# A change to a kernel

A Trainium2 kernel in raw Bass. Each change is traced through the code before it is run; then its result is given, and at the end why.

## The inputs

From the reference program:

~~~python
D_MODEL = 1024
BATCH = 1
SEQ = 256
DEPTH = 1
ATT_HEADS = 8
ATT_KV_HEADS = 2
ATT_HEAD_DIM = 64
ATT_GROUP = ATT_HEADS // ATT_KV_HEADS
WINDOW = 128
BLOCK = 128
ML_HEADS = 4
ML_HEAD_DIM = 128
ML_CHUNK = 64
CONV_WIDTH = 4
MEM_LEN = 256
X_HEADS = 4
X_HEAD_DIM = 128
N_GROUPS = 4
EXPERTS_PER_GROUP = 8
N_EXPERTS = N_GROUPS * EXPERTS_PER_GROUP
TOP_K = 2
D_EXPERT = 512
MOE_BLOCK = 128
EPS = 1e-6
ATT_Q = ATT_HEADS * ATT_HEAD_DIM
ATT_KV = ATT_KV_HEADS * ATT_HEAD_DIM
ML_W = ML_HEADS * ML_HEAD_DIM
MIX_WIDTH = ATT_Q + ML_W
IN_SPLITS = [ATT_Q, ATT_KV, ATT_KV, 2 * ML_W, ML_W, ML_W, 2 * ML_HEADS]
IN_COLS = sum(IN_SPLITS)
IN_OFFSETS = [int(v) for v in np.cumsum(IN_SPLITS)[:-1]]
DEPTH_2 = 2
N_MIXERS = 4
D_FF = 2816
REL_BUCKETS = 32
REL_MAX_DIST = 2048
REL_HEADS = 8
A_HEADS = 8
A_HEAD_DIM = D_MODEL // A_HEADS
IDX_HEADS = 8
IDX_DIM = 64
TOPK_MAX = 256
Q_BLOCK = 128
A_IN = 3 * D_MODEL + IDX_HEADS * IDX_DIM + IDX_DIM + IDX_HEADS
B_CHUNK = 128
B_GROUPS = 8
def setup_inputs(seed=0):
    out = dict(first_inputs(seed))
    for name, value in second_inputs(seed + 1).items():
        if name != "x":
            out[name + "_2"] = value
    return out
def setup_inputs(seed=0):
    import zlib
    import numpy as np
    out = dict(_drawn_inputs(seed))
    spreads = {}
    factors = {'norm_cross': 8.0,
     'norm_mem': 4.162,
     'b_router_group': 16.131,
     'b_router_expert': 4.452,
     'b_b_in_2': 4.06,
     'b_ln_g_2': 3.416,
     'b_ln_b_2': 8.0,
     'norm_ffn': 3.106,
     'b_b_sp_2': 3.334}
    for name, (base, spread) in spreads.items():
        noise = np.random.default_rng([zlib.crc32(name.encode()), seed]).standard_normal(out[name].shape)
        drawn = base * np.exp(spread * noise) if base else spread * noise
        out[name] = __import__('jax').numpy.asarray(drawn.astype(out[name].dtype))
    for name, factor in factors.items():
        out[name] = (out[name] * factor).astype(out[name].dtype)
    return out
~~~

## The kernel

This version passes the check below. Parts that the changes do not touch are left out, as marked.

~~~python
import itertools
import numpy as np
import concourse.bass as bass
from concourse import mybir
from contextlib import ExitStack
F32 = mybir.dt.float32
F32R = mybir.dt.float32r
I32 = mybir.dt.int32
ALU = mybir.AluOpType
ACT = mybir.ActivationFunctionType
AX = mybir.AxisListType
NEG = -1.0e30
# ... lines 13 to 27 left out
T = range(2)
# ... lines 29 to 61 left out
    def up(self, name):
        assert name not in self.now, name
        self.n += self.step
        self.now[name] = self.n
        return self.sem, self.step
    def at(self, name):
        assert not self.known or name in self.known, name
        return self.sem, self.known.get(name, self.step)
# ... lines 70 to 147 left out
    parts, at = weight_parts()
# ... lines 149 to 156 left out
    buffer, left, after, extra = {}, {}, {}, {}
# ... lines 158 to 164 left out
        after[j] = None
# ... lines 166 to 180 left out
    at, oldest = {}, list(OPEN)
# ... lines 182 to 186 left out
    return at, sorted(RINGS, key=lambda p: (oldest.index(RINGS[p]), p))
# ... lines 188 to 192 left out
class Kernel:
    def __init__(self, nc, ctx, a, out, counts):
# ... lines 195 to 203 left out
        self.w_hi, self.w_lo, self.w_used = make("w_hi"), make("w_lo"), make("w_used")
        self.d = {n: make("d_" + n, 16) for n in LANDINGS}
        self.parts, self.at = weight_parts()
# ... lines 207 to 222 left out
        self.buffer, self.left, self.after, self.extra = split_plan(split, self.at["a_out"])
        for x in range(SPLIT):
            self.left[f0 + x] = max(i for i in self.expert if place[i] in SPLITS)
        at = self.place
# ... lines 227 to 233 left out
        self.XT = (at("XTh", 15912, 8, 256, dtype=F32R), at("XTl", 17960, 8, 256, dtype=F32R))
        self.wh = at("wh", 20008, SPLIT, PART, dtype=F32R)
        self.wl = at("wl", 26152, SPLIT, PART, dtype=F32R)
        self.PS = ctx.enter_context(nc.psum_tensor("PS", [128, 4096], F32))
# ... lines 238 to 242 left out
        self.late, self.places, self.before, self.slot = late, late[:, 0:256], late[:, 256:288], late[:, 288:296]
# ... lines 244 to 299 left out
        self.rt, self.both = here("rt", 6080, 2, 36), here("both", 5248, 2, 32, dtype=F32R)
# ... lines 301 to 325 left out
        self.hs = here("hs", 0, 4, 256)
# ... lines 327 to 363 left out
    def bank(self, b, n=512, o=0):
# ... lines 365 to 394 left out
        both = (self.wh[:, b, :], self.wl[:, b, :]) if b < SPLIT else self.more_a
# ... lines 396 to 414 left out
def fill_places(sp, k, some):
    for place, h in some:
        i = k.at["moe"] + OPEN.index(place)
        for ready in opened(k, place, h):
            sp.wait_ge(*ready)
# ... lines 420 to 424 left out
def load_part(sp, k, i):
# ... lines 426 to 430 left out
        both = k.a["wt"][k.part_at[i]:k.part_at[i + 2]].rearrange("(p n) -> p n", p=128)
# ... lines 432 to 435 left out
    if i in k.expert:
        if j == k.at["gate", 0][0]:
            for q in T:
                o = slice(1024 * q, 1024 * q + 1024)
# ... lines 440 to 463 left out
def split_hi(s, k, i):
# ... lines 465 to 469 left out
    s.activation(k.pieces(i)[0], k.raw(i), ACT.Copy).then_inc(*k.w_hi.up(i))
def split_lo(v, k, i):
    if i is None:
        return
    v.wait_ge(*k.w_hi.at(i))
    h, l = k.pieces(i)
    v.tensor_tensor(l, k.raw(i), h.bitcast(F32), ALU.subtract).then_inc(*k.w_lo.up(i))
HALVES = (slice(0, 1024), slice(1024, 2048))
def split_half_hi(s, k, i):
    s.wait_ge(*k.landing(i).at(i))
    s.activation(k.pieces(i)[0][:, HALVES[1]], k.raw(i)[:, HALVES[1]], ACT.Copy).then_inc(*k.w_hi.up(i))
def split_half_lo(v, k, i):
    h, l = [y[:, HALVES[1]] for y in k.pieces(i)]
    v.wait_ge(*k.w_hi.at(i))
    v.tensor_tensor(l, k.raw(i)[:, HALVES[1]], h.bitcast(F32), ALU.subtract).then_inc(*k.w_lo.up(i))
def quarter(x):
    return slice(512 * x, 512 * x + 512)
def quarter_name(i, x):
    return i if x == 3 else f"quarter{i}.{x}"
def split_quarter_hi(s, k, i, x):
    s.wait_ge(*(k.landing(i).at(i) if x > 1 else k.d[f"half{i}"].at(i)))
    s.activation(k.pieces(i)[0][:, quarter(x)], k.raw(i)[:, quarter(x)], ACT.Copy).then_inc(
        *k.w_hi.up(quarter_name(i, x)))
def split_quarter_lo(v, k, i, x):
    h, l = [y[:, quarter(x)] for y in k.pieces(i)]
    v.wait_ge(*k.w_hi.at(quarter_name(i, x)))
    v.tensor_tensor(l, k.raw(i)[:, quarter(x)], h.bitcast(F32), ALU.subtract).then_inc(
# ... lines 497 to 524 left out
def enter_gain(v, k, m, t, nn, ready, landed=None, gain=None, xg=None, x=None):
    if (t, nn) == (0, 0):
        v.wait_ge(*(k.d["gain"].at(m.name) if landed is None else landed))
    v.wait_ge(*ready)
# ... lines 529 to 531 left out
def enter_high(s, k, m, t, h, xt=None, halves=T):
    for nn in halves:
        s.wait_ge(*m.pe.at(f"xt{t}.{nn}"))
        s.activation((k.XT if xt is None else xt)[0][:, 4 * nn:4 * nn + 4, 128 * t:128 * t + 128],
                     k.bank(entry_bank(h, t, nn)).rearrange("p (k i) -> p k i", k=4), ACT.Copy).then_inc(
            *m.s.up(f"xh{t}.{nn}"))
def enter_scalar(s, k, m, t, h, ready, xg=None):
    enter_high(s, k, m, t, h)
    enter_squares(s, k, m, t, ready, xg)
# ... lines 541 to 548 left out
def plain_copy(s, k, t, nn):
    s.wait_ge(*k.moe.pe.at(f"xt{t}.{nn}"))
    s.activation(k.xcol[nn][:, :, 128 * t:128 * t + 128],
                 k.bank(nn).rearrange("p (k i) -> p k i", k=4), ACT.Copy).then_inc(*k.moe.s.up(f"xc{t}.{nn}"))
# ... lines 553 to 555 left out
def half_squares(s, k, nn):
    o = slice(512 * nn, 512 * nn + 512)
# ... lines 558 to 560 left out
def residual_in(s, k, t, nn):
    s.wait_ge(*k.cross.v.at(f"xx{t}.{nn}"))
    s.activation(k.bank(4 + 2 * t + nn), k.X[:, t, 512 * nn:512 * nn + 512], ACT.Copy).then_inc(
        *k.moe.s.up(f"xp{t}.{nn}"))
def enter_squares(s, k, m, t, ready, xg=None):
    s.wait_ge(*ready)
    s.activation((k.xg_ if xg is None else xg)[:, t, :], k.X[:, t, :], ACT.Square,
                 accum_out=k.ss[:, t:t + 1]).then_inc(*m.s.up(f"sq{t}"))
def enter_low(v, k, m, t, h, xt=None, halves=T):
    for nn in halves:
        hi, lo = [x[:, 4 * nn:4 * nn + 4, 128 * t:128 * t + 128] for x in (k.XT if xt is None else xt)]
        v.wait_ge(*m.s.at(f"xh{t}.{nn}"))
        v.tensor_tensor(lo, k.bank(entry_bank(h, t, nn)).rearrange("p (k i) -> p k i", k=4), hi.bitcast(F32),
                        ALU.subtract).then_inc(*m.v.up(f"xl{t}.{nn}"))
# ... lines 575 to 661 left out
def rows_part(pe, k, i, xt, p, nparts, jobs, more=None):
    pe.wait_ge(*k.w_lo.at(i))
    w = k.weights(i)
    for b, t, c0, c1 in jobs:
        for j in range(4):
            kk = 4 * p + j
            edge = kk == 0, kk == 4 * nparts - 1
            if t is None:
                mm = cols_of(pe, k, b, xt, kk, w, j, c0, c1, *edge)
            else:
                mm = rows_of(pe, k.bank(b, c1 - c0), xt, kk, t, w, j, c0, c1, *edge)
    if more is None:
        mm.then_inc(*k.w_used.up(i))
    elif more:
        mm.then_inc(*more)
# ... lines 677 to 698 left out
        pe.matmul(k.bank(b, 128), lhsT=left, rhs=right, start=True, stop=True)
def first_tensor(pe, k):
    m, PS, bank, XT, MT, M = k.first, k.PS, k.bank, k.XT, k.MT, k.memory
# ... lines 702 to 745 left out
    rows_part(pe, k, i + 2, XT, 0, 2, C_JOBS)
    enter_tensor(pe, k, M, 0, MEM_BANKS, k.memg)
    rows_part(pe, k, i + 3, XT, 1, 2, C_JOBS)
# ... lines 749 to 773 left out
    def values(t):
        for h in range(8):
            kv = 64 * (h // 4)
            for j in range(t + 1):
                mm = pe.matmul(bank(6, 64, 64 * h), lhsT=k.pT[:, (t + 1) * h + j, :], rhs=k.va[:, j, kv:kv + 64],
                               start=j == 0, stop=j == t)
        mm.then_inc(*m.pe.up(f"av{t}"))
# ... lines 781 to 798 left out
    values(0)
# ... lines 800 to 807 left out
    values(1)
# ... lines 809 to 826 left out
    rows_part(pe, k, i + 10, XT, 0, 2, rows[0:1], ())
# ... lines 828 to 830 left out
    rows_part(pe, k, i + 10, XT, 0, 2, rows[1:2])
    decay(1)
    forget(0)
    rows_part(pe, k, i + 11, XT, 1, 2, rows[0:1], m.pe.up("og0"))
# ... lines 835 to 837 left out
    rows_part(pe, k, i + 11, XT, 1, 2, rows[1:2])
    pe.wait_ge(*m.s.at("th0"))
    rows_part(pe, k, i + 12, MT, 0, 2, rows[0:1], ())
    pe.wait_ge(*m.s.at("th1"))
    rows_part(pe, k, i + 12, MT, 0, 2, rows[1:2])
# ... lines 843 to 851 left out
    rows_part(pe, k, i + 13, MT, 1, 2, rows)
# ... lines 853 to 972 left out
    pe.wait_ge(*c.v.at("ol0"))
# ... lines 974 to 996 left out
def first_vector(v, k):
    m, PS, bank, XT, M, c = k.first, k.PS, k.bank, k.XT, k.memory, k.cross
# ... lines 999 to 1066 left out
    v.tensor_tensor(lf3, lf3, ga3, ALU.subtract).then_inc(*m.v.up("lf"))
# ... lines 1068 to 1177 left out
    for t in T:
        h, l = [x[:, 0:4, 128 * t:128 * t + 128] for x in XT]
        v.wait_ge(*m.s.at(f"ah{t}"))
        v.tensor_tensor(l, bank(2 + t).rearrange("p (k i) -> p k i", k=4), h.bitcast(F32), ALU.subtract).then_inc(
# ... lines 1182 to 1200 left out
    for t in T:
        h, l = [x[:, 4:8, 128 * t:128 * t + 128] for x in XT]
        v.wait_ge(*m.s.at(f"hh{t}"))
        v.tensor_tensor(l, bank(2 + t).rearrange("p (k i) -> p k i", k=4), h.bitcast(F32), ALU.subtract).then_inc(
# ... lines 1205 to 1239 left out
    def low(t):
        h, l = [x[:, 0:4, 128 * t:128 * t + 128] for x in XT]
        v.wait_ge(*c.s.at(f"oh{t}"))
        v.tensor_tensor(l, bank(t).rearrange("p (h s) -> p h s", h=4), h.bitcast(F32), ALU.subtract).then_inc(
            *c.v.up(f"ol{t}"))
# ... lines 1245 to 1254 left out
    low(0)
# ... lines 1256 to 1261 left out
    low(1)
# ... lines 1263 to 1269 left out
def first_scalar(s, k):
    m, PS, bank, a, XT, M, c = k.first, k.PS, k.bank, k.a, k.XT, k.memory, k.cross
# ... lines 1272 to 1289 left out
    s.activation(k.frow, PS[0:8, 3072:3584], ACT.Copy).then_inc(*m.s.up("frow"))
    split_hi(s, k, k.after[i + 1])
    for t in T:
        s.wait_ge(*m.g.at(f"rs{t}"))
        s.wait_ge(*k.w_used.at(i + 1))
        s.activation(k.vm[:, t, :], bank(4 + t), ACT.Copy, scale=k.rstd[:, t:t + 1]).then_inc(*m.s.up(f"vm{t}"))
# ... lines 1296 to 1318 left out
    def turned(t, b, n0):
        s.wait_ge(*m.pe.at(f"pt{t}.{n0}"))
        s.activation(k.pT[:, n0:n0 + 8, :].rearrange("p a b -> p (a b)"), PS[:, 512 * b:512 * b + 1024],
                     ACT.Copy).then_inc(*m.s.up(f"pT{t}.{n0}"))
# ... lines 1323 to 1332 left out
    s.activation(k.crow, PS[0:4, 3584:3840], ACT.Copy).then_inc(*m.s.up("crow"))
# ... lines 1334 to 1353 left out
    for n in range(3):
        s.wait_ge(*m.pe.at(f"st{n}"))
        s.activation(k.pT[:, 4 * n:4 * n + 4, :].rearrange("p a b -> p (a b)"), bank(TURNED[n]), ACT.Copy).then_inc(
            *m.s.up(f"sT{n}"))
    s.wait_ge(*M.g.at("rs1"))
    for t in T:
        s.activation(k.vc[:, t, :], bank(2 + t), ACT.Copy, scale=k.rstdm[:, t:t + 1]).then_inc(*m.s.up(f"vc{t}"))
    split_hi(s, k, k.after[i + 13])
    split_hi(s, k, k.after[i + 14])
    for t in T:
        s.wait_ge(*m.pe.at(f"at{t}"))
        s.activation(XT[0][:, 0:4, 128 * t:128 * t + 128], bank(2 + t).rearrange("p (k i) -> p k i", k=4),
                     ACT.Copy).then_inc(*m.s.up(f"ah{t}"))
# ... lines 1367 to 1375 left out
    for t in T:
        s.wait_ge(*m.pe.at(f"ht{t}"))
        s.activation(XT[0][:, 4:8, 128 * t:128 * t + 128], bank(2 + t).rearrange("p (k i) -> p k i", k=4),
                     ACT.Copy).then_inc(*m.s.up(f"hh{t}"))
# ... lines 1380 to 1386 left out
    def row(t):
        s.wait_ge(*(k.w_used.at(i + 1) if t else c.pe.at("q0")))
        s.activation(k.qrow[:, t, :], bank(t), ACT.Copy).then_inc(*c.s.up(f"q{t}"))
# ... lines 1390 to 1392 left out
    s.activation(k.upper_r, k.upper, ACT.Copy).then_inc(*k.moe.s.up("upper"))
    row(1)
    s.wait_ge(*c.pe.at("qt1"))
    s.activation(k.qcT[:, :, 128:256], bank(5).rearrange("p (h s) -> p h s", h=4), ACT.Copy).then_inc(*c.s.up("qt1"))
# ... lines 1397 to 1403 left out
    def high(t):
        s.wait_ge(*c.pe.at(f"o{t}"))
        s.activation(XT[0][:, 0:4, 128 * t:128 * t + 128], bank(t).rearrange("p (h s) -> p h s", h=4),
                     ACT.Copy).then_inc(*c.s.up(f"oh{t}"))
    exp_pair(0, 0)
    exp_pair(0, 1)
    for x in T:
        s.wait_ge(*c.pe.at(("ph0", "pt0")[x]))
        s.activation(k.pcT[:, 0, 4 * x:4 * x + 4].rearrange("p a b -> p (a b)"), bank(2 + x), ACT.Copy).then_inc(
            *c.s.up(f"pT0.{x}"))
    exp_pair(1, 0)
    high(0)
    exp_pair(1, 1)
    s.wait_ge(*c.pe.at("pt1"))
    s.activation(k.pcT[:, 1].rearrange("p a b -> p (a b)"), PS[:, 3072:4096], ACT.Copy).then_inc(*c.s.up("pT1"))
    high(1)
# ... lines 1420 to 1485 left out
    m, bank = k.moe, k.bank
# ... lines 1487 to 1563 left out
def chunk_product(pe, k, i, n, b, left, first, final):
    for x in T:
        o = slice(64 * x, 64 * x + 64)
# ... lines 1567 to 1589 left out
    m, bank = k.moe, k.bank
# ... lines 1591 to 1694 left out
def moe_vector(v, k):
    m, bank = k.moe, k.bank
# ... lines 1697 to 1721 left out
        v.tensor_scalar(k.both[:, t], hit[:, t], NEVER, None, ALU.is_gt).then_inc(*m.v.up("both" + p))
# ... lines 1723 to 1728 left out
    def parted(t):
# ... lines 1730 to 1735 left out
        v.tensor_tensor(o12[:, 1, t], k.both[:, t].bitcast(F32), o12[:, 0, t], ALU.subtract).then_inc(*m.v.up(f"o2.{t}"))
# ... lines 1737 to 1760 left out
    v.tensor_tensor(k.gx, k.rt[:, :, 0:4], groups[:, :, 0:1].broadcast_to([128, 2, 4]), ALU.subtract).then_inc(
        *m.v.up("gx"))
    v.tensor_tensor(st[:, 2:4], best[:, :, 1], best[:, :, 0], ALU.subtract).then_inc(*m.v.up("ed"))
# ... lines 1764 to 1783 left out
def slots_ranks(v, k, m, ready, ranks, out, p=""):
    v.wait_ge(*ready)
# ... lines 1786 to 1793 left out
def seats_first(s, k, j):
    s.wait_ge(*k.moe.pe.at(f"xt{j}.0g"))
    for x in range(4):
        one = s.activation(k.xgT[j % 2][:, x, :], k.bank(2, 128, 128 * x), ACT.Copy, scale=k.col("ffn", x))
    one.then_inc(*k.moe.s.up(f"xc{j}.0g"))
def seats_zero(s, k):
    s.wait_ge(*k.moe.pe.at("xt0.1g"))
    for x in range(4):
        one = s.activation(k.xgT[0][:, 4 + x, :], k.bank(3, 128, 128 * x), ACT.Copy, scale=k.col("ffn", 4 + x))
# ... lines 1803 to 1818 left out
def experts_vector(v, k):
    m, bank = k.moe, k.bank
# ... lines 1821 to 1826 left out
    def low(j, nn):
        o = slice(512 * nn, 512 * nn + 512)
        v.wait_ge(*m.s.at(f"yh{j}.{nn}"))
        v.scalar_tensor_tensor(k.y[1][:, o], bank(2 + nn), k.gseat[:, j:j + 1], k.y[0][:, o].bitcast(F32), ALU.mult,
                               ALU.subtract).then_inc(*m.v.up(f"yl{j}.{nn}"))
# ... lines 1832 to 1837 left out
    for j in PAIRS:
        places(j)
        if j:
            low(j - 1, 0)
# ... lines 1842 to 1847 left out
            low(j - 1, 1)
# ... lines 1849 to 1858 left out
    def entered(t, nn):
        o = slice(512 * nn, 512 * nn + 512)
# ... lines 1861 to 1863 left out
    def split_low(x):
        h, l = [y[:, HALVES[x]] for y in k.pieces(a)]
        v.wait_ge(*k.w_hi.at(a if x else "f0"))
        v.tensor_tensor(l, k.raw(a)[:, HALVES[x]], h.bitcast(F32), ALU.subtract).then_inc(*k.w_lo.up(a if x else "f0"))
    split_low(0)
    low(15, 0)
# ... lines 1870 to 1873 left out
    low(15, 1)
# ... lines 1875 to 1898 left out
    m, PS = k.moe, k.PS
# ... lines 1900 to 1913 left out
def experts_scalar(s, k):
    m, bank = k.moe, k.bank
    s.wait_ge(*m.v.at("gseat"))
    def high(j, nn):
        s.wait_ge(*k.w_used.at(k.at["down", j][nn]))
        if j:
            s.wait_ge(*m.pe.at(f"c{j - 1}"))
        s.activation(k.y[0][:, 512 * nn:512 * nn + 512], bank(2 + nn), ACT.Copy,
                     scale=k.gseat[:, j:j + 1]).then_inc(*m.s.up(f"yh{j}.{nn}"))
    def turned(j):
# ... lines 1924 to 1926 left out
        s.activation(k.hT_.rearrange("p k i -> p (k i)"), bank(1), ACT.Copy).then_inc(*m.s.up(f"hc{j}"))
    for j in PAIRS:
        if j:
            turned(j - 1)
        if j == 15:
            s.wait_ge(*k.w_used.at(max(i for i in k.expert if k.lands[i] == "uc")))
            for nn in T:
                s.wait_ge(*m.pe.at(f"fin{4 * nn}"))
                s.activation(k.gfin[:, 512 * nn:512 * nn + 512], bank(2 + nn), ACT.Copy).then_inc(*m.s.up(f"fin{4 * nn}"))
# ... lines 1936 to 1938 left out
        s.activation(k.sg, bank(0), ACT.Silu, scale=k.rseat[:, j:j + 1]).then_inc(*m.s.up(f"si{j}"))
        if j:
            high(j - 1, 0)
            high(j - 1, 1)
# ... lines 1943 to 1945 left out
    def residual(t, nn):
        s.wait_ge(*f.v.at(f"xg{t}.{nn}"))
        s.activation(k.X[:, t, 512 * nn:512 * nn + 512], bank(4 + 2 * t + nn), ACT.Copy).then_inc(*m.s.up(f"x{t}.{nn}"))
    def split_high(x):
        s.wait_ge(*(k.landing(a) if x else k.d["halff"]).at(a))
        s.activation(k.pieces(a)[0][:, HALVES[x]], k.raw(a)[:, HALVES[x]], ACT.Copy).then_inc(
# ... lines 1952 to 1955 left out
    high(15, 0)
# ... lines 1957 to 1960 left out
    high(15, 1)
# ... lines 1962 to 1976 left out
    m, bank = k.rest, k.bank
# ... lines 1978 to 2022 left out
    m, bank = k.rest, k.bank
# ... lines 2024 to 2059 left out
def rest_scalar(s, k):
    m = k.rest
    for t in T:
        s.wait_ge(*m.v.at(f"xg{t}"))
        s.activation(k.xsm[:, t, :], k.xsm[:, t, :], ACT.Copy, scale=k.rstd[:, t:t + 1]).then_inc(*m.s.up(f"xn{t}"))
# ... lines 2065 to 2152 left out
def ffn_tensor(pe, k, m, i, h, nxt):
# ... lines 2154 to 2162 left out
    for c in range(1, 11):
# ... lines 2164 to 2169 left out
        rows_part(pe, k, i + 2 * c, k.XT, 0, 2, jobs)
# ... lines 2171 to 2173 left out
        rows_part(pe, k, i + 2 * c + 1, k.XT, 1, 2, jobs)
# ... lines 2175 to 2184 left out
def ffn_vector(v, k, m, i, h, nxt):
    def turn(c, b):
        for t in T:
            hi, lo = [x[:, 2 * c:2 * c + 2, 128 * t:128 * t + 128] for x in k.hT]
            v.wait_ge(*m.s.at(f"th{c}.{t}"))
            v.tensor_tensor(lo, k.bank(b[t], 256).rearrange("p (k i) -> p k i", k=2), hi.bitcast(F32),
                            ALU.subtract).then_inc(*m.v.up(f"tl{c}.{t}"))
    for c in range(11):
# ... lines 2193 to 2196 left out
        for t in T:
            slot = 2 * (c % 2) + t
            v.wait_ge(*m.s.at(f"si{c}.{t}"))
            v.scalar_tensor_tensor(k.hr[:, slot, :], k.bank(k.gate_bank(m, h, c, t), 256, 256), k.rstd[:, t:t + 1],
                                   k.hs[:, slot, :], ALU.mult, ALU.mult).then_inc(*m.v.up(f"pr{c}.{t}"))
# ... lines 2202 to 2207 left out
def ffn_scalar(s, k, m, i, h, nxt, factor):
    def turn(c, b):
        for t in T:
            s.wait_ge(*m.pe.at(f"ht{c}.{t}"))
            s.activation(k.hT[0][:, 2 * c:2 * c + 2, 128 * t:128 * t + 128],
                         k.bank(b[t], 256).rearrange("p (k i) -> p k i", k=2), ACT.Copy).then_inc(
                *m.s.up(f"th{c}.{t}"))
    for c in range(11):
# ... lines 2216 to 2222 left out
        for t in T:
            if c >= 2:
                s.wait_ge(*m.v.at(f"pr{c - 2}.{t}"))
            s.activation(k.hs[:, 2 * (c % 2) + t, :], k.bank(k.gate_bank(m, h, c, t), 256), ACT.Silu,
# ... lines 2227 to 2245 left out
A_HEADS = ((slice(0, 8),), (slice(0, 4), slice(4, 8)))
# ... lines 2247 to 2257 left out
            mm.then_inc(*k.w_used.up(i + p))
        elif p:
            mm.then_inc(*m.pe.up(f"{name}.{c}"))
def a_tensor(pe, k, nxt):
    m, PS, XT, bank = k.A, k.PS, k.XT, k.bank
    i = k.at["a_in"]
    first_rows(pe, k, m, i, 4)
    a_columns(pe, k, i + 2, 0, "qi", None)
    pe.wait_ge(*m.v.at("diag"))
    for t in T:
        mm = pe.matmul(bank(3, 128, 128 * t), lhsT=k.ones, rhs=k.diag[:, t, :], start=True, stop=True)
    mm.then_inc(*m.pe.up("rb"))
    a_columns(pe, k, i + 2, 1, "qi", None)
    pe.wait_ge(*k.w_lo.at(i + 4))
    for kk in range(8):
        mm = cols_of(pe, k, 2, XT, kk, k.weights(i + 4), kk, 0, 72, kk == 0, kk == 7)
    mm.then_inc(*k.w_used.up(i + 4))
    def index(b, t, n0, n1):
        for n in range(n0, n1):
            h = head_at(n)
            lo = 64 * (h % 2)
            mm = pe.matmul(PS[:, 512 * b + A_W[t] * (n - n0):512 * b + A_W[t] * (n - n0 + 1)],
                           lhsT=k.qi[lo:lo + 64, h // 2, 128 * t:128 * t + 128],
                           rhs=(k.ki2 if lo else k.ki)[lo:lo + 64, 0:A_W[t]], start=True, stop=True)
        mm.then_inc(*m.pe.up(f"ix{t}.{n0}"))
    i += 5
    a_columns(pe, k, i, 0, "q0", "qi")
    pe.wait_ge(*m.v.at("rb"))
    pe.wait_ge(*m.v.at("ki"))
    for t in T:
        mm = pe.transpose(bank(3, 8, 8 * t), k.ki[64:72, 128 * t:128 * t + 128], k.ident[64:72, 64:72])
    mm.then_inc(*m.pe.up("wi"))
    pe.wait_ge(*m.v.at("va1"))
    pe.wait_ge(*k.d["ki"].at("ki"))
    index(0, 0, 0, 8)
    a_columns(pe, k, i, 1, "q0", "qi")
    pe.wait_ge(*m.s.at("re0.0"))
    index(0, 1, 0, 4)
    a_columns(pe, k, i + 2, 0, "q1", "q0")
    pe.wait_ge(*m.v.at("wi"))
    index(2, 1, 4, 8)
    a_columns(pe, k, i + 2, 1, "q1", "q0")
    for p in T:
        a_columns(pe, k, i + 4, p, "k0", "q1")
    for p in T:
        a_columns(pe, k, i + 6, p, "k1", "k0")
    def scores(t):
        n = 512 // A_W[t]
        pe.wait_ge(*m.s.at("ident"))
        pe.wait_ge(*m.v.at(f"mask{t}"))
        for b in range(8 // n):
            pe.matmul(bank(4 * t + b).rearrange("p (h s) -> p h s", h=n), lhsT=k.ident_r,
                      rhs=k.mk[t].unsqueeze(1).broadcast_to([128, n, A_W[t]]), start=True, stop=False)
            for h in range(n * b, n * b + n):
                mm = pe.matmul(PS[:, 2048 * t + A_W[t] * h:2048 * t + A_W[t] * (h + 1)],
                               lhsT=k.qA[:, h, 128 * t:128 * t + 128], rhs=k.kA[:, h, 0:A_W[t]], start=False,
                               stop=h == n * b + n - 1)
            if t and b % 2:
                mm.then_inc(*m.pe.up(f"sc1.{b // 2}"))
        if t == 0:
            mm.then_inc(*m.pe.up("sc0.0"))
    def turn(t, b, n0):
        for n in range(n0, n0 + 8):
            h, j = (n, 0) if t == 0 else (n // 2, n % 2)
            mm = pe.transpose(PS[:, 512 * b + 128 * (n - n0):512 * b + 128 * (n - n0 + 1)],
                              k.La[t][:, h, 128 * j:128 * j + 128], k.ident)
        mm.then_inc(*m.pe.up(f"pt{t}.{n0}"))
    def values(t, b, h0, h1):
        for h in range(h0, h1):
            for j in range(t + 1):
                n = (t + 1) * h + j
                mm = pe.matmul(PS[:, 512 * b + 128 * h:512 * b + 128 * h + 128],
                               lhsT=k.vA[:, j, 128 * h:128 * h + 128], rhs=k.pa[t][:, 128 * n:128 * n + 128],
                               start=j == 0, stop=j == t)
        return mm
    pe.wait_ge(*m.v.at("k1.3"))
    pe.wait_ge(*m.s.at("re1.0"))
    scores(0)
    pe.wait_ge(*m.s.at("re1.4"))
    rows_part(pe, k, i + 8, XT, 0, 2, [(2 + t, t, 0, 512) for t in T])
# ... lines 2338 to 2348 stand in the diff
    turn(1, 6, 8)
    i = k.at["a_out"]
    def out(p, t):
        nn = p // 2
        if t == 0:
            pe.wait_ge(*k.w_lo.at(i + p))
        w = k.weights(i + p)
        for j in range(4):
            kk = 4 * (p % 2) + j
            mm = rows_of(pe, bank(4 + 2 * t + nn), XT, kk, t, w, j, 0, 512, kk == 0, kk == 7)
        if t:
# ... lines 2360 to 2369 stand in the diff
    for p in range(4):
        out(p, 1)
        if p == 1:
            enter_tensor(pe, k, nxt, 0, 0)
def a_vector(v, k, nxt):
    m, PS, XT, bank = k.A, k.PS, k.XT, k.bank
    i = k.at["a_in"]
    v.wait_ge(*m.g.at("rs1"))
    for t in T:
        v.tensor_scalar(k.diag[:, t, :], k.ident, k.rstd[:, t:t + 1], None, ALU.mult).then_inc(
            *m.v.up(("diag0", "diag")[t]))
    split_lo(v, k, k.after[i])
    v.wait_ge(*k.w_used.at(i + 1))
    for t in T:
        v.tensor_scalar(k.vA[:, t, 0:512], bank(t), k.rstd[:, t:t + 1], None, ALU.mult).then_inc(*m.v.up(f"va{t}"))
    split_lo(v, k, k.after[i + 1])
    v.wait_ge(*m.pe.at("rb"))
    v.tensor_copy(k.rb, bank(3, 256)).then_inc(*m.v.up("rb"))
    split_lo(v, k, k.after[i + 2])
    v.wait_ge(*m.v.at("rb"))
    def leave(name, c, dst, last):
        v.wait_ge(*(k.w_used.at(last) if c == 3 else m.pe.at(f"{name}.{c}")))
# ... lines 2392 to 2400 stand in the diff
    rel = k.La
    def index(t, n):
        h = 8 * t + head_at(n)
        if n == 0:
            v.wait_ge(*m.s.at(f"re{t}.0"))
            v.wait_ge(*m.v.at("wi"))
            v.tensor_scalar(k.sc[t], rel[t][:, 0, :], k.wi[:, h:h + 1], None, ALU.mult).then_inc(*m.v.up(f"ix{t}.0"))
            return
        if n == 4 and t:
            v.wait_ge(*m.s.at("re1.4"))
        v.wait_ge(*m.v.at(f"ix{t}.{n - 1}"))
        v.scalar_tensor_tensor(k.sc[t], rel[t][:, n, :], k.wi[:, h:h + 1], k.sc[t], ALU.mult, ALU.add).then_inc(
            *m.v.up(f"ix{t}.{n}"))
    def begin(t):
        v.wait_ge(*m.v.at(f"ix{t}.7"))
        v.tensor_tensor(k.sc[t], k.sc[t], k.causal[:, t, 0:A_W[t]], ALU.add).then_inc(*m.v.up(f"rp{t}.-1"))
    def choose(t, r):
        w = [x[:, 0:A_W[t]] for x in (k.w0, k.w1)]
        cur = w[(r - 1) % 2] if r else k.sc[t]
        v.wait_ge(*m.v.at(f"rp{t}.{r - 1}"))
        v.max(k.best, cur).then_inc(*m.v.up(f"mx{t}.{r}"))
        v.wait_ge(*m.v.at(f"mx{t}.{r}"))
        v.match_replace(w[r % 2], k.best, cur, GONE).then_inc(*m.v.up(f"rp{t}.{r}"))
    def hide(t):
        cur = k.w1[:, 0:A_W[t]]
        v.wait_ge(*m.v.at(f"rp{t}.7"))
        v.tensor_scalar(cur, cur, -2.0e38, None, ALU.is_gt).then_inc(*m.v.up(f"gt{t}"))
        v.wait_ge(*m.v.at(f"gt{t}"))
        v.scalar_tensor_tensor(k.mk[t], cur, NEG, k.causal[:, t, 0:A_W[t]], ALU.mult, ALU.add).then_inc(
            *m.v.up(f"mask{t}"))
    i += 5
    split_lo(v, k, k.after[i])
    for n in range(8):
        index(0, n)
    begin(0)
    for c in range(4):
        leave("q0", c, k.qA[:, c, :], i + 1)
        choose(0, c)
    split_lo(v, k, k.after[i + 1])
    for r in range(4, 8):
        choose(0, r)
    hide(0)
    split_lo(v, k, k.after[i + 2])
    for c in range(4):
        leave("q1", c, k.qA[:, 4 + c, :], i + 3)
        index(1, c)
    split_lo(v, k, k.after[i + 3])
    for n in range(4, 8):
        index(1, n)
    begin(1)
    choose(1, 0)
    split_lo(v, k, k.after[i + 4])
    for c in range(4):
        leave("k0", c, k.kA[:, c, :], i + 5)
    for r in range(1, 4):
        choose(1, r)
# ... lines 2457 to 2466 stand in the diff
        p, hs = f"{t}.{x}", A_HEADS[t][x]
        sc = PS[:, 2048 * t:2048 * t + 8 * A_W[t]].rearrange("p (h s) -> p h s", h=8)
        v.wait_ge(*m.pe.at("sc" + p))
        v.wait_ge(*k.d["bt"].at(1))
        v.scalar_tensor_tensor(k.La[t][:, hs], sc[:, hs], 128 ** -0.5, k.BT[t][:, hs], ALU.mult, ALU.add).then_inc(
            *m.v.up("La" + p))
        v.wait_ge(*m.v.at("La" + p))
        v.tensor_reduce(m8[t][:, hs], k.La[t][:, hs], AX.X, ALU.max).then_inc(*m.v.up("Lm" + p))
        v.wait_ge(*m.v.at("Lm" + p))
        v.tensor_scalar(m8[t][:, hs], m8[t][:, hs], -1.0, None, ALU.mult).then_inc(*m.v.up("Ln" + p))
    def shares(t, x):
        p, hs = f"{t}.{x}", A_HEADS[t][x]
        v.wait_ge(*m.s.at("ex" + p))
        v.reciprocal(d8[t][:, hs], d8[t][:, hs]).then_inc(*m.v.up("dr" + p))
# ... lines 2481 to 2503 stand in the diff
    low(1)
    split_lo(v, k, k.extra[i])
    for nn in T:
        v.wait_ge(*m.pe.at(f"d0.{nn}"))
        add_rows(v, k, m, f"x0.{nn}", 0, nn, 4 + nn)
        enter_gain(v, k, nxt, 0, nn, m.v.at(f"x0.{nn}"))
    split_lo(v, k, k.after[i])
    v.wait_ge(*k.w_used.at(i + 1))
    add_rows(v, k, m, "x1.0", 1, 0, 6)
    enter_gain(v, k, nxt, 1, 0, m.v.at("x1.0"))
    enter_vector(v, k, nxt, 0, 0)
    for p in (1, 2):
        split_lo(v, k, k.after[i + p])
    v.wait_ge(*k.w_used.at(i + 3))
    add_rows(v, k, m, "x1.1", 1, 1, 7)
    enter_gain(v, k, nxt, 1, 1, m.v.at("x1.1"))
    enter_vector(v, k, nxt, 1, 0)
    split_lo(v, k, k.after[i + 3])
def a_scalar(s, k, nxt):
    m, PS, XT = k.A, k.PS, k.XT
    def relu(t, b, n0, n1):
        s.wait_ge(*m.pe.at(f"ix{t}.{n0}"))
        s.activation(k.La[t][:, n0:n1, :].rearrange("p h s -> p (h s)"),
                     PS[:, 512 * b:512 * b + A_W[t] * (n1 - n0)], ACT.Relu).then_inc(*m.s.up(f"re{t}.{n0}"))
    def exps(t, x):
        s.wait_ge(*m.v.at(f"Ln{t}.{x}"))
        for h in range(A_HEADS[t][x].start, A_HEADS[t][x].stop):
            ex = s.activation(k.La[t][:, h, :], k.La[t][:, h, :], ACT.Exp, bias=k.mx[:, 8 * t + h:8 * t + h + 1],
                              accum_out=k.dn[:, 8 * t + h:8 * t + h + 1])
        ex.then_inc(*m.s.up(f"ex{t}.{x}"))
    def turned(t, b, n0):
# ... lines 2535 to 2545 stand in the diff
    s.activation(k.ident_r, k.ident, ACT.Copy).then_inc(*m.s.up("ident"))
    for p in range(4, 6):
        split_hi(s, k, k.after[i + p])
    relu(0, 0, 0, 8)
    split_hi(s, k, k.after[i + 6])
    relu(1, 0, 0, 4)
    split_hi(s, k, k.after[i + 7])
    relu(1, 2, 4, 8)
    for p in range(8, 13):
        split_hi(s, k, k.after[i + p])
    exps(0, 0)
    split_hi(s, k, k.after[i + 13])
# ... lines 2558 to 2564 stand in the diff
    i = k.at["a_out"]
    high(1)
    split_hi(s, k, k.extra[i])
    split_hi(s, k, k.after[i])
    enter_scalar(s, k, nxt, 0, 0, m.v.at("x0.1"))
    split_hi(s, k, k.after[i + 1])
    split_hi(s, k, k.after[i + 2])
    enter_scalar(s, k, nxt, 1, 0, m.v.at("x1.1"))
    split_hi(s, k, k.after[i + 3])
def a_gpsimd(g, k):
    m = k.A
    g.wait_ge(*k.f0.v.at("x1.1"))
    for t in T:
        src = bass.AP(tensor=k.toep.tensor, offset=255 - 128 * t, ap=[[511, 128], [65536, 8], [1, A_W[t]]])
        g.dma_start(k.BT[t], src).then_inc(*k.d["bt"].up(t))
    enter_gpsimd(g, k, m)
    load_gain(g, k, k.f1, k.a["norm_g_2"][0, 2], m.v.at("xg1.1"))
    g.wait_ge(*m.v.at("ki"))
    g.dma_start(k.ki2[64:128, :], k.ki[0:64, :]).then_inc(*k.d["ki"].up("ki"))
B_BANKS = ((4, 5), (6, 7), (2, 3), (0, 1))
MIXED_AFTER = {1: (0, 1), 2: (2,), 3: (3,), 4: (4, 5)}
def b_tensor(pe, k, nxt):
    m, bank, XT = k.B, k.bank, k.XT
    i = k.at["b_in"]
    first_rows(pe, k, m, i, 0)
    pe.wait_ge(*k.d["wsp"].at("wsp"))
    for q in T:
        for j in range(4):
            mm = pe.transpose(bank(q, 128, 128 * j), k.wsp[:, 4 * q + j, :], k.ident)
        mm.then_inc(*m.pe.up(f"wst{q}"))
    pe.wait_ge(*k.d["bcol"].at(2))
    pe.transpose(bank(2, 72), k.rows[0:72, :], k.ident[0:72, 0:72]).then_inc(*m.pe.up("bcol"))
    pe.wait_ge(*m.v.at("diag1"))
    for t in T:
        mm = pe.matmul(bank(3, 128, 128 * t), lhsT=k.ones, rhs=k.diagb[:, t, :], start=True, stop=True)
    mm.then_inc(*m.pe.up("rb"))
    for n in range(1, 6):
        jobs = [(B_BANKS[n % 4][t], t, 0, 512) for t in T]
        if n == 2:
            pe.wait_ge(*m.v.at("bcol"))
            pe.wait_ge(*m.v.at("rb"))
        if n == 3:
            pe.wait_ge(*m.s.at("wsum"))
        if n >= 4:
            pe.wait_ge(*m.v.at(f"z{n - 4}.1"))
        for p in range(2):
            rows_part(pe, k, i + 2 * n + p, XT, p, 2, jobs)
        if n == 1:
            pe.wait_ge(*m.v.at("wst1"))
            for q in T:
                mm = pe.matmul(bank(q), lhsT=k.ones, rhs=k.wst[:, 4 * q:4 * q + 4, :].rearrange("p a b -> p (a b)"),
                               start=True, stop=True)
            mm.then_inc(*m.pe.up("wsum"))
    def mixed(n):
        pe.wait_ge(*m.v.at(f"ln{n}.1"))
        if n >= 2:
            pe.wait_ge(*m.v.at(f"g{n - 2}.3"))
        for j in range(4):
            for t in T:
                mm = pe.matmul(bank(2 * (n % 2) + j // 2, 128, 256 * (j % 2) + 128 * t),
                               lhsT=k.vv[:, n, t, 128 * j:128 * j + 128], rhs=k.wst[:, (4 * n + j) // 3, :], start=True,
                               stop=True)
        mm.then_inc(*m.pe.up(f"mix{n}"))
    i += 12
    z4, z5 = m.v.at("z4.1"), m.v.at("z5.1")
    for n in range(6):
        past = [m.v.at(f"u{n - 1}.{c}") for c in range(4)] if n else (z4, z4, z5, z5)
        for p in range(2):
            columns_part(pe, k, m, i + 2 * n + p, p, XT, (4, 5, 6, 7), f"u{n}", past)
        if n == 0:
            pe.wait_ge(*m.v.at("z3.1"))
        for x in MIXED_AFTER.get(n, ()):
            mixed(x)
    i = k.at["b_out"]
    pe.wait_ge(*m.v.at("g5.3"))
    for p in range(9):
        if p % 2 == 0:
            pe.wait_ge(*m.v.at(f"yl{p // 2}"))
        deep_step(pe, k, i + p, k.yT, p, 24, 0)
    pe.wait_ge(*m.v.at("yl5"))
    deep_tail(pe, k, m, i, k.yT, 24, 0, nxt)
def b_vector(v, k, nxt):
    m, bank = k.B, k.bank
# ... lines 2648 to 2683 left out
    def normal(n):
        for t in T:
            v.wait_ge(*m.g.at(f"sd{t}"))
            v.tensor_scalar(k.vv[:, n, t, :], k.vv[:, n, t, :], k.mv[:, 2 * t:2 * t + 1], k.mv[:, 2 * t + 1:2 * t + 2],
                            ALU.subtract, ALU.mult).then_inc(*m.v.up(f"ln{n}.{t}"))
# ... lines 2689 to 2712 left out
    def low(n):
        h, l = [x[:, 4 * n:4 * n + 4, :] for x in k.yT]
        v.wait_ge(*m.s.at(f"yh{n}"))
        v.tensor_tensor(l, k.uT[:, 4 * n:4 * n + 4, :], h.bitcast(F32), ALU.subtract).then_inc(*m.v.up(f"yl{n}"))
    i += 12
    for n in range(6):
# ... lines 2719 to 2721 left out
        if n == 5:
            low(4)
# ... lines 2724 to 2738 left out
        if n == 2:
# ... lines 2740 to 2742 left out
            low(0)
        if n == 3:
# ... lines 2745 to 2747 left out
            low(1)
        if n == 4:
# ... lines 2750 to 2752 left out
            low(2)
# ... lines 2754 to 2756 left out
            low(3)
    product(5)
    low(5)
# ... lines 2760 to 2763 left out
def b_scalar(s, k, nxt):
    m = k.B
    i = k.at["b_in"]
    for n in range(6):
# ... lines 2768 to 2772 left out
        if n == 1:
            s.wait_ge(*m.pe.at("wsum"))
            s.activation(k.wsum.rearrange("p a b -> p (a b)"), k.PS[:, 0:1024], ACT.Copy).then_inc(*m.s.up("wsum"))
# ... lines 2776 to 2782 left out
    def high(n):
        s.wait_ge(*m.v.at(f"y{n}"))
        s.activation(k.yT[0][:, 4 * n:4 * n + 4, :], k.uT[:, 4 * n:4 * n + 4, :], ACT.Copy).then_inc(*m.s.up(f"yh{n}"))
    i += 12
    for n in range(6):
        if n == 5:
            high(3)
        split_hi(s, k, k.after[i + 2 * n])
        if n == 5:
            high(4)
        split_hi(s, k, k.after[i + 2 * n + 1])
        turned(n)
        if 2 <= n < 5:
            high(n - 2)
    high(5)
# ... lines 2798 to 2862 left out
def scalar_program(s, k):
# ... lines 2864 to 2879 left out
    for nn, total in enumerate((k.ss, k.ss2)):
        o = slice(512 * nn, 512 * nn + 512)
# ... lines 2882 to 2886 left out
    s.activation(k.xg_[:, 1, 512:1024], k.xg_[:, 1, 512:1024], ACT.Copy, scale=k.rstd[:, 1:2]).then_inc(
# ... lines 2888 to 2959 left out
    arrays.update(in_cst=cst, in_hot=hot, in_zero=np.zeros((1, 1024), np.float32), in_wt=packed_weights(inputs))
# ... lines 2961 to 2969 left out
~~~

## The check

Each version is built for the chip and then run in the instruction-level simulator with its race detector on. The run must end, and the outputs must be finite and agree with the reference within bounds. A version can fail by a data race, a semaphore race, a deadlock, NaN or inf, wrong values, a read of memory that it has not written, or a refusal by the build. The simulator fills memory that was never written with NaN and refuses most reads of bytes that still belong to an earlier tile.

## Change 1, to the kernel above

~~~diff
--- before.py
+++ after.py
@@ -2338,11 +2338,13 @@
     scores(1)
     pe.wait_ge(*m.v.at("p0.0"))
     turn(0, 0, 0)
-    rows_part(pe, k, i + 9, XT, 1, 2, [(2 + t, t, 0, 512) for t in T])
+    rows_part(pe, k, i + 9, XT, 1, 2, [(2, 0, 0, 512)], m.pe.up("vb0"))
+    rows_part(pe, k, i + 9, XT, 1, 2, [(3, 1, 0, 512)])
     pe.wait_ge(*m.s.at("pa0.0"))
     values(0, 0, 0, 4)
+    pe.wait_ge(*m.v.at("vb0"))
+    values(0, 0, 4, 8).then_inc(*m.pe.up("o0"))
     pe.wait_ge(*m.v.at("vb1"))
-    values(0, 0, 4, 8).then_inc(*m.pe.up("o0"))
     pe.wait_ge(*m.v.at("p1.0"))
     turn(1, 2, 0)
     pe.wait_ge(*m.v.at("p1.1"))
@@ -2360,10 +2362,11 @@
             mm.then_inc(*k.w_used.up(i + p))
         elif p % 2:
             mm.then_inc(*m.pe.up(f"d0.{nn}"))
-    pe.wait_ge(*m.v.at("ol0"))
+    pe.wait_ge(*m.v.at("ol0.0"))
     out(0, 0)
     pe.wait_ge(*m.s.at("pa1.8"))
     values(1, 2, 0, 8).then_inc(*m.pe.up("o1"))
+    pe.wait_ge(*m.v.at("ol0.1"))
     for p in range(1, 4):
         out(p, 0)
     pe.wait_ge(*m.v.at("ol1"))
@@ -2392,9 +2395,9 @@
         v.tensor_tensor(dst, bank(4 + c, 256), k.rb, ALU.mult).then_inc(*m.v.up(f"{name}.{c}"))
     for c in range(4):
         leave("qi", c, k.qi[:, c, :], i + 3)
-    split_lo(v, k, k.after[i + 3])
     v.wait_ge(*k.w_used.at(i + 4))
     v.tensor_tensor(k.ki[0:72, :], PS[0:72, 1024:1280], k.rb[0:72, :], ALU.mult).then_inc(*m.v.up("ki"))
+    split_lo(v, k, k.after[i + 3])
     split_lo(v, k, k.after[i + 4])
     v.wait_ge(*m.pe.at("wi"))
     v.tensor_scalar(k.wi, bank(3, 16), 8 ** -0.5 / 8, None, ALU.mult).then_inc(*m.v.up("wi"))
@@ -2457,10 +2460,9 @@
     split_lo(v, k, k.after[i + 5])
     for r in range(4, 7):
         choose(1, r)
-    split_lo(v, k, k.after[i + 6])
+    choose(1, 7)
     for c in range(4):
         leave("k1", c, k.kA[:, 4 + c, :], i + 7)
-    choose(1, 7)
     hide(1)
     m8, d8 = [[x[:, 8 * t:8 * t + 8] for t in T] for x in (k.mx, k.dn)]
     def logits(t, x):
@@ -2481,23 +2483,27 @@
         v.wait_ge(*m.v.at("dr" + p))
         v.tensor_tensor(k.La[t][:, hs], k.La[t][:, hs], wide(d8[t][:, hs], hs.stop - hs.start, A_W[t]),
                         ALU.mult).then_inc(*m.v.up("p" + p))
-    def low(t):
-        h, l = [x[:, :, 128 * t:128 * t + 128] for x in XT]
-        v.wait_ge(*m.s.at(f"oh{t}"))
-        v.tensor_tensor(l, PS[:, 1024 * t:1024 * t + 1024].rearrange("p (h s) -> p h s", h=8), h.bitcast(F32),
-                        ALU.subtract).then_inc(*m.v.up(f"ol{t}"))
+    def low(t, hs=slice(0, 8), x=""):
+        h, l = [y[:, hs, 128 * t:128 * t + 128] for y in XT]
+        v.wait_ge(*m.s.at(f"oh{t}{x}"))
+        v.tensor_tensor(l, PS[:, 1024 * t:1024 * t + 1024].rearrange("p (h s) -> p h s", h=8)[:, hs], h.bitcast(F32),
+                        ALU.subtract).then_inc(*m.v.up(f"ol{t}{x}"))
     logits(0, 0)
+    split_lo(v, k, k.after[i + 6])
     split_lo(v, k, k.after[i + 7])
     shares(0, 0)
     logits(1, 0)
     logits(1, 1)
     shares(1, 0)
-    v.wait_ge(*k.w_used.at(i + 9))
-    for t in T:
+    def second_values(t, ready):
+        v.wait_ge(*ready)
         v.tensor_scalar(k.vA[:, t, 512:1024], bank(2 + t), k.rstd[:, t:t + 1], None, ALU.mult).then_inc(
             *m.v.up(f"vb{t}"))
+    second_values(0, m.pe.at("vb0"))
+    second_values(1, k.w_used.at(i + 9))
     shares(1, 1)
-    low(0)
+    for x in T:
+        low(0, slice(4 * x, 4 * x + 4), f".{x}")
     split_lo(v, k, k.after[i + 8])
     split_lo(v, k, k.after[i + 9])
     i = k.at["a_out"]
@@ -2535,11 +2541,12 @@
         s.wait_ge(*m.pe.at(f"pt{t}.{n0}"))
         s.activation(k.pa[t][:, 128 * n0:128 * n0 + 1024], PS[:, 512 * b:512 * b + 1024], ACT.Copy).then_inc(
             *m.s.up(f"pa{t}.{n0}"))
-    def high(t):
-        s.wait_ge(*m.pe.at(f"o{t}"))
-        s.activation(XT[0][:, :, 128 * t:128 * t + 128],
-                     PS[:, 1024 * t:1024 * t + 1024].rearrange("p (h s) -> p h s", h=8), ACT.Copy).then_inc(
-            *m.s.up(f"oh{t}"))
+    def high(t, hs=slice(0, 8), x=""):
+        if x != ".1":
+            s.wait_ge(*m.pe.at(f"o{t}"))
+        s.activation(XT[0][:, hs, 128 * t:128 * t + 128],
+                     PS[:, 1024 * t:1024 * t + 1024].rearrange("p (h s) -> p h s", h=8)[:, hs], ACT.Copy).then_inc(
+            *m.s.up(f"oh{t}{x}"))
     i = k.at["a_in"]
     for p in range(4):
         split_hi(s, k, k.after[i + p])
@@ -2558,7 +2565,8 @@
     turned(0, 0, 0)
     exps(1, 0)
     exps(1, 1)
-    high(0)
+    for x in T:
+        high(0, slice(4 * x, 4 * x + 4), f".{x}")
     turned(1, 2, 0)
     turned(1, 6, 8)
     split_hi(s, k, k.after[i + 14])
~~~

### Trace

Step 1. The hunks in order.
- a_tensor: the single `rows_part` of part i+9 becomes two calls, bank 2 with a new pe increment "vb0" and bank 3 with `w_used`. `values(0, 0, 4, 8)` now waits for v "vb0", and the "vb1" wait moves below it.
- a_tensor: the wait for "ol0" becomes "ol0.0" before `out(0, 0)`, plus "ol0.1" before `out(1..3, 0)`.
- a_vector: `split_lo` of after[a_in+3] moves behind the `ki` write.
- a_vector: `choose(1, 7)` moves ahead of the k1 leaves. `split_lo` of after[a_in+11] moves behind `logits(0, 0)`.
- a_vector: `low` takes a head slice, `second_values` splits the vb copies, and `low(0)` runs as two halves.
- a_scalar: `high` takes a head slice, and `high(0)` runs as two halves.

Step 2. Does the split product still accumulate correctly? With p=1 and nparts=2, kk runs 4..7, so `edge` is False at the start and True only at kk=7. Bank 2 gets t=0 and bank 3 gets t=1, both opened by part i+8. Between the parts the PE issues `scores(1)` (banks 4..7) and `turn(0, 0, 0)` (banks 0,1), so no start flag clears bits in banks 2 or 3. The two calls issue the same matmuls in the same order as before. `more=m.pe.up("vb0")` is a nonempty tuple, so `mm.then_inc(*more)` runs. The second call has more None and raises `w_used` for i+9 once. The semaphore moves once per name.

Step 3. Can the vector engine read bank 2 too early, or collide in it? `second_values(0, m.pe.at("vb0"))` waits for the last bank 2 matmul. The PE may then be writing bank 3, a different bank. The Trainium skill's PSUM page places the collision at the same bank and quadrant, so this pair is clean. `second_values(1, k.w_used.at(i + 9))` waits for the last bank 3 matmul. Each copy has its own producer's completion.

Step 4. Does `values(0, 0, 4, 8)` need t=1 of vA? For t=0, `range(t + 1)` gives only j=0, with h=4..7 reading `k.vA[:, 0, 512:1024]`. That is exactly the "vb0" output. Its other operand, pa[0] columns 512..1023, is covered by `pa0.0`, waited above. It writes bank 1, whose transposes were read by `turned(0, 0, 0)` before pa0.0. Then comes `turn(1, 2, 0)`, which overwrites banks 2 and 3. The pe has waited for v "vb1" by then, and vb1 follows vb0 on the vector engine. `values(1, 2, 0, 8)`, which reads j=1, is later still.

Step 5. Could `high(0, ...)` overwrite XT while the PE still reads it? Its write to `XT[0][:, 0:4, 0:128]` waits for "o0", now raised before the vb1 wait. Both i+9 calls precede `values(0, 0, 4, 8)` on the PE, and the tensor engine page says matmuls start and complete in program order. So o0 covers the last XT read of i+9, on t=1 as well. The second half has no wait of its own (`if x != ".1"`), but the scalar engine waited for o0 just before the first half. It needs nothing further.

Step 6. Do the halves of `high` and `low` touch one bank together? Heads 0..3 of `PS[:, 0:1024]` are bank 0, heads 4..7 are bank 1. `low` .0 waits for oh0.0 and reads bank 0, while `high` .1 reads bank 1. `low` .1 waits for oh0.1. There is no common bank, and the XT slices are disjoint: 0:4 and 4:8. Each instruction reads one PSUM tensor, and the fp32 subtract writes SBUF.

Step 7. Does `out` read only finished heads? `out(0, 0)`: p=0, kk = 0..3, which is the first half, covered by "ol0.0"; it writes bank 4. `out(1, 0)`: kk = 4..7, after "ol0.1". p=2 uses kk 0..3 and p=3 uses 4..7, both covered. `values(1, 2, 0, 8)` between them does not read XT. The later `enter_tensor(..., 0, 0)` may reuse banks 0 and 1, and ol0.1 also says both vector reads of them ended; the scalar reads ended earlier. For t=1, the defaults keep the names "oh1", "ol1" and "o1". Any left-out line naming the old "ol0" or "oh0" of A cannot be judged.

Step 8. Can the moved `split_lo` of after[a_in+3] lock the queue? The vector engine now waits first for w_used(a_in+4), so the PE must have w_lo(a_in+4). With wh at 20008 and wl at 26152, 6144 words over parts of 2048 gives three buffers, so that part would be after[a_in+1], whose `split_lo` ran earlier. The moved one would be a_in+6. The ki write needs rb, waited above. The order of w_lo increments is unchanged. No cycle appears.

Step 9. Same question for after[a_in+11], likely part a_in+14. Before it the vector engine now needs k1.0..k1.3, hide(1), "sc0.0" and `k.d["bt"].at(1)`. The PE reaches sc0.0 before the `rows_part` of a_in+13, wanting only k1.3, re1.0, ident and mask0. None needs the moved split. The scalar engine's relus precede its `split_hi` of p=8..12, so re1.0 comes earlier. `exps(0, 0)` stands behind the p=12 `split_hi`, whose landing might need a raw buffer freed by the moved split; but `logits(0, 0)` does not wait for exps, so the vector engine frees it. The PE wants w_lo(a_in+14) after p0.0, and the split precedes `shares(0, 0)`. It holds even if the buffer distance were two.

Step 10. `choose(1, 7)`: r=7 reads w0 and writes w1, after waiting for rp1.6, which also covers the reuse of `k.best`. `hide(1)` waits for rp1.7. The k1 leaves write only kA[:, 4..7]. The PE's wait for k1.3 gets a larger count, and choose(1,7) needs nothing from the PE, so no deadlock.

Step 11. Did the removed w_hi wait protect anything? `logits(0, 0)` overwrites La[0], whose relu data the same engine consumed in index 0..7, with ix0.7 waited in `begin(0)`. The k1 leaves keep their own pe or w_used waits. Nothing printed relied on it.

Step 12. No fault found. The riskiest new access is the scalar write of XT right after o0, closed by in-order PE completion behind both i+9 calls; next is the bank 2 read, closed by `m.pe.at("vb0")`. The remaining risk is left-out lines that name ol0 or oh0, or memory that overlaps vA. The forecast is a pass.

Verdict before the run: it passes the check (chance of passing: 90 in 100).

### Result

The version passed the check. It also gave the right result on a Trainium2 chip.

## Why change 1 passed

A near version failed with a data race:

~~~text
PsumBankConflict: PSUM bank conflict (core 0): DVE READ(PS) and the earlier PE WRITE(PS) both use PSUM bank 3, partitions 0-31, and nothing orders them: the earlier instruction is PE instruction #3852 and engine DVE is only synchronized with PE instructions through #3837.
Prior Instruction I-7692 :  PE Matmult out=[dt.float32@PS_set+1792:[[4096, 128], [1, 128]]] in=[dt.float32@cst_49_set:[[1828, 128], [1, 128]], dt.float32@La1_176_set+768:[[2048, 128], [1, 128]]] start_tensor_calc=True stop_tensor_calc=True is_transpose=True tile_size=(128, 128) tile_position=(0, 0) 
[cut]
~~~

From that version to this one:

~~~diff
--- before.py
+++ after.py
@@ -2345,4 +2345,5 @@
     pe.wait_ge(*m.v.at("vb0"))
     values(0, 0, 4, 8).then_inc(*m.pe.up("o0"))
+    pe.wait_ge(*m.v.at("vb1"))
     pe.wait_ge(*m.v.at("p1.0"))
     turn(1, 2, 0)
@@ -2500,6 +2501,6 @@
             *m.v.up(f"vb{t}"))
     second_values(0, m.pe.at("vb0"))
+    second_values(1, k.w_used.at(i + 9))
     shares(1, 1)
-    second_values(1, k.w_used.at(i + 9))
     for x in T:
         low(0, slice(4 * x, 4 * x + 4), f".{x}")
~~~

The place most easily broken is bank 3. `turn(1, 2, 0)` writes eight 128-column transposes from column 1024, so it covers banks 2 and 3, which `second_values` reads through `bank(2 + t)`. The PE waits for "p1.0" before it, but `shares(1, 0)` raises "p1.0" before either half of `second_values` runs, so that wait says nothing about the reads. `pe.wait_ge(*m.v.at("vb0"))` covers bank 2 and `pe.wait_ge(*m.v.at("vb1"))` covers bank 3.

The near version lacked the "vb1" wait and read bank 3 after `shares(1, 1)`. Its message names a transpose to PS+1792 from La1+768. In `turn` that is n=6: 1024+128·6 = 1792, head 3, j=0, in bank 3. The DVE reader is not printed; it is likely `second_values(1, ...)`, synchronised with the PE only up to an earlier instruction.

The rule, from the message and the PSUM page, is that two engines on one bank and quadrant must be ordered. The early "o0" is safe too: both i+9 calls precede it on the PE, and matmuls complete in program order (tensor engine page), so `high(0, ...)` cannot overwrite XT under them. Keeping the new wait with the late read was not run.

The trace in hindsight. The forecast was right. Step 4 decided it: it saw that `turn(1, 2, 0)` overwrites banks 2 and 3 and that the PE "has waited for v "vb1" by then". It did not add that "p1.0" would not have covered that read. Step 12 ranked the XT write and the bank 2 read as riskiest; the near failure was on bank 3. The buffer distance in step 8 and the part mapping in step 9 were inferred, since the plan's lines are left out. The pass settles the doubts about deadlock and about left-out users of the old "ol0" and "oh0" in this build.

To carry over. When one wait on a PSUM evacuation is split into several, check that the next writer of those banks waits for every part, and that a neighbouring wait such as "p1.0" is not raised before the read it seems to cover.
